# A change to a kernel

A Trainium2 kernel in Tile for eight cores. Each change is traced through the code before it is run; then its result is given, and at the end why.

## The inputs

From the reference program:

~~~python
D_MODEL = 1024
BATCH = 1
SEQ = 256
DEPTH = 2
CONV_DIM = 512
CONV_WIDTH = 31
SB_HEADS = 8
SB_HEAD_DIM = 64
SB_DIM = SB_HEADS * SB_HEAD_DIM
SB_BLOCK = 128
GLA_HEADS = 4
GLA_DK = 128
GLA_DV = 128
GLA_KDIM = GLA_HEADS * GLA_DK
GLA_VDIM = GLA_HEADS * GLA_DV
GLA_GATE_RANK = 16
GLA_GATE_TAU = 16.0
GLA_CHUNK = 64
N_BRANCH = 3
IN_SIZES = (2 * CONV_DIM, 3 * SB_DIM, GLA_KDIM, GLA_KDIM, GLA_VDIM, GLA_VDIM, GLA_GATE_RANK, N_BRANCH * D_MODEL)
IN_COLS = 2 * CONV_DIM + 3 * SB_DIM + 2 * GLA_KDIM + 2 * GLA_VDIM + GLA_GATE_RANK + N_BRANCH * D_MODEL
D_FF = 2816
N_EXPERTS = 8
TOP_K = 2
D_FF_EXPERT = 3584
N_ADA = 6
EPS = 1e-6
kernel_name = 'hybrid_gated_conv_stickbreak_gla_moe'
_drawn_inputs = setup_float32
def setup_float32(seed: int = 0) -> dict:
    key = jax.random.key(0)
    ks = iter(jax.random.split(key, 40))
    def nrm(shape, scale):
        return jax.random.normal(next(ks), shape, jnp.float32) * scale
    def gain(shape):
        return 1.0 + nrm(shape, 0.02)
    L = DEPTH
    ND = (DEPTH + 1) // 2
    NM = DEPTH // 2
    return {
        'x': nrm((BATCH, SEQ, D_MODEL), 1.0),
        'c': nrm((BATCH, D_MODEL), 1.0),
        'ada_w': nrm((L, D_MODEL, N_ADA * D_MODEL), 0.5 * D_MODEL ** -0.5),
        'ada_b': nrm((L, N_ADA * D_MODEL), 0.02),
        'mix_pre_g': gain((L, D_MODEL)),
        'mix_post_g': gain((L, D_MODEL)),
        'ffn_pre_g': gain((L, D_MODEL)),
        'ffn_post_g': gain((L, D_MODEL)),
        'w_in': nrm((L, D_MODEL, IN_COLS), D_MODEL ** -0.5),
        'gla_a2': nrm((L, GLA_GATE_RANK, GLA_KDIM), GLA_GATE_RANK ** -0.5),
        'gla_a_b': nrm((L, GLA_KDIM), 0.02),
        'conv_dw': nrm((L, CONV_WIDTH, CONV_DIM), CONV_WIDTH ** -0.5),
        'conv_dw_b': nrm((L, CONV_DIM), 0.02),
        'conv_ln_g': gain((L, CONV_DIM)),
        'conv_ln_b': nrm((L, CONV_DIM), 0.02),
        'gla_norm_g': gain((L, GLA_VDIM)),
        'w_conv_out': nrm((L, CONV_DIM, D_MODEL), CONV_DIM ** -0.5),
        'w_sb_out': nrm((L, SB_DIM, D_MODEL), SB_DIM ** -0.5),
        'w_gla_out': nrm((L, GLA_VDIM, D_MODEL), GLA_VDIM ** -0.5),
        'w_o': nrm((L, D_MODEL, D_MODEL), D_MODEL ** -0.5),
        'ffn_w_gate': nrm((ND, D_MODEL, D_FF), D_MODEL ** -0.5),
        'ffn_w_up': nrm((ND, D_MODEL, D_FF), D_MODEL ** -0.5),
        'ffn_w_down': nrm((ND, D_FF, D_MODEL), D_FF ** -0.5),
        'router_w': nrm((NM, D_MODEL, N_EXPERTS), D_MODEL ** -0.5),
        'moe_w_gate': nrm((NM, N_EXPERTS, D_MODEL, D_FF_EXPERT), D_MODEL ** -0.5),
        'moe_w_up': nrm((NM, N_EXPERTS, D_MODEL, D_FF_EXPERT), D_MODEL ** -0.5),
        'moe_w_down': nrm((NM, N_EXPERTS, D_FF_EXPERT, D_MODEL), D_FF_EXPERT ** -0.5),
    }
def setup_float32(seed=0):
    import zlib
    import numpy as np
    out = dict(_drawn_inputs(seed))
    spreads = {}
    factors = {'mix_post_g': 2.83,
     'ffn_post_g': 4.062,
     'gla_a_b': 8.0,
     'conv_dw_b': 4.358,
     'conv_ln_g': 3.386,
     'gla_norm_g': 8.0}
    for name, (base, spread) in spreads.items():
        noise = np.random.default_rng([zlib.crc32(name.encode()), seed]).standard_normal(out[name].shape)
        drawn = base * np.exp(spread * noise) if base else spread * noise
        out[name] = __import__('jax').numpy.asarray(drawn.astype(out[name].dtype))
    for name, factor in factors.items():
        out[name] = (out[name] * factor).astype(out[name].dtype)
    return out
def setup_inputs():
    return {k: jnp.asarray(v).astype(jnp.bfloat16) for k, v in setup_float32(0).items()}
~~~

## The kernel

This version passes the check below. Parts that the changes do not touch are left out, as marked.

~~~python
from concourse import mybir
import concourse.bass as bass
F32 = mybir.dt.float32
BF = mybir.dt.bfloat16
H16 = mybir.dt.float16
AF = mybir.ActivationFunctionType
OP = mybir.AluOpType
AXL = mybir.AxisListType
AX = ("core_a", "core_b", "hbm")
HD = ("core_a", "core_b")
G8 = [list(range(8))]
EPS = 1e-6
def input_shard_spec():
    return {
        "ada_w": (None, None, AX),
        "ada_b": (None, AX),
        "gla_a2": (None, None, HD),
        "gla_a_b": (None, HD),
        "conv_dw": (None, None, AX),
        "conv_dw_b": (None, AX),
        "conv_ln_g": (None, AX),
        "conv_ln_b": (None, AX),
# ... lines 23 to 34 left out
def bc_mid(ap, n):
    p, f = ap.shape
    return ap.unsqueeze(1).broadcast_to([p, n, f])
def bc_last(ap, n):
    p, f = ap.shape
    return ap.unsqueeze(2).broadcast_to([p, f, n])
def kernel(tc, ins, outs):
    nc = tc.nc
    V, A, P, PE = nc.vector, nc.scalar, nc.gpsimd, nc.tensor
# ... lines 44 to 53 left out
    def ps(name, dt=F32, w=512):
        return psp.tile([128, w], dt, name=name, tag="bank")
    def dyn(w, base, width, stride):
        return w[:, bass.ds(pid * stride + base, width)].rearrange("(k p) f -> p k f", p=128)
    phase = [None, []]
    dep = mybir.DependencyInfo(mybir.DependencyClass.NoSync, mybir.DependencyReason.DATA)
    def after(r, *qs):
        for q in qs:
            tc.add_manual_dep(r.ins, q.ins.name, dep, reason="order")
        return r
    def busy(n, r):
        pw = ps("warm")
        for _ in range(n):
            r = after(PE.matmul(pw[:, 0:256], lhsT=idh[:], rhs=iof[:].rearrange("p a s -> p (a s)"), start=True, stop=True), r)
        return r
    def ACT(o, i, f, **kw):
        r = A.activation(o, i, f, **kw)
        if f in (AF.Exp, AF.Ln, AF.Tanh) and phase[0] is not None:
            tc.add_manual_dep(r.ins, phase[0].ins.name, dep, reason="table phase")
            phase[1].append(r)
        return r
    def set_phase(nm):
        p = A.preload_act_table_set(nm)
        for r in phase[1]:
            tc.add_manual_dep(p.ins, r.ins.name, dep, reason="table phase")
        phase[0], phase[1] = p, []
    def sigmoid(o, x):
        V.tensor_scalar_max(o, x, -80.0)
        ACT(o, o, AF.Exp, scale=-1.0)
        ACT(o, o, AF.Ln, bias=1.0)
        ACT(o, o, AF.Exp, scale=-1.0)
    def sig_mul(o, e, x):
        V.tensor_scalar_add(e, e, 1.0)
        V.reciprocal(e, e)
        V.tensor_tensor(o, x, e, OP.mult)
    def rsqrt(o, i, eps, scale=1.0):
        ACT(o, i, AF.Ln, bias=eps, scale=scale)
        ACT(o, o, AF.Exp, scale=-0.5)
    set_phase("natural_log_exp_and_others")
    zer = cst.tile([8, 512], H16, name="zer")
    V.memset(zer[:], 0.0)
    epst = cst.tile([128, 3], F32, name="epst")
    for i, v in enumerate((EPS, 1024 * EPS, 128 * EPS)):
        V.memset(epst[:, i:i + 1], v)
    onesf = cst.tile([128, 128], F32, name="onesf")
    V.memset(onesf[:], 1.0)
    negones = wk.tile([128, 128], F32, name="negones", tag="t1k", bufs=14)
    V.memset(negones[:], -1.0)
    idf = cst.tile([128, 128], F32, name="idf")
    P.affine_select(out=idf[:], in_=onesf[:], pattern=[[-1, 128]], compare_op=OP.is_equal, fill=0.0, base=0, channel_multiplier=1)
    idb = cst.tile([128, 128], BF, name="idb")
    V.tensor_copy(idb[:], idf[:])
    idh = cst.tile([128, 128], H16, name="idh")
    consts = [V.tensor_copy(idh[:], idf[:])]
    msk = cst.tile([128, 128], F32, name="msk")
    P.affine_select(out=msk[:], in_=onesf[:], pattern=[[1, 128]], compare_op=OP.is_gt, fill=0.0, base=0, channel_multiplier=-1)
    mneg = cst.tile([128, 128], BF, name="mneg")
    V.tensor_scalar(mneg[:], msk[:], 30000.0, -30000.0, OP.mult, OP.add)
    nu = cst.tile([128, 128], F32, name="nu")
    P.affine_select(out=nu[:], in_=negones[:], pattern=[[-1, 128]], compare_op=OP.is_ge, fill=0.0, base=0, channel_multiplier=1)
    nuh = cst.tile([128, 128], H16, name="nuh")
    consts.append(V.tensor_copy(nuh[:], nu[:]))
    noh = cst.tile([128, 128], H16, name="noh")
    V.memset(noh[:], -1.0)
    mg = cst.tile([128, 128], F32, name="mg")
    P.affine_select(out=mg[:], in_=onesf[:], pattern=[[1, 128]], compare_op=OP.is_ge, fill=0.0, base=0, channel_multiplier=-1)
    P.memset(mg[0:64, 64:128], 0.0)
    mgb = cst.tile([8, 8], BF, name="mgb")
    V.tensor_copy(mgb[:], mg[0:8, 0:8])
    smk = cst.tile([128, 256], F32, name="smk")
    V.memset(smk[:], 1.0)
    V.memset(smk[:].rearrange("p (n c) -> p n c", n=4)[:, :, 0:1], 0.0)
    sel = cst.tile([128, 2], F32, name="sel")
# ... lines 127 to 129 left out
    sel8 = cst.tile([128, 8, 2], F32, name="sel8")
# ... lines 131 to 133 left out
    selt = cst.tile([16, 128], F32, name="selt")
    consts.append(V.tensor_copy(selt[:], pst[0:16, 0:128]))
    ioi = cst.tile([128, 129], mybir.dt.int32, name="ioi")
    P.iota(ioi[:, 0:128], pattern=[[1, 128]], base=1, channel_multiplier=0)
    P.iota(ioi[:, 128:129], pattern=[[0, 1]], base=1, channel_multiplier=1)
    iof = cst.tile([128, 2, 128], H16, name="iof")
    V.tensor_copy(iof[:, 0, :], ioi[:, 0:128])
    V.tensor_scalar_add(iof[:, 1, :], iof[:, 0, :], 128.0)
    iop = cst.tile([128, 4], F32, name="iop")
# ... lines 143 to 145 left out
    onesh = cst.tile([8, 128], H16, name="onesh")
    V.memset(onesh[:], 1.0)
    rowsA = cst.tile([20, 128], BF, name="rowsA")
    nc.sync.dma_start(out=rowsA[0:8, :], in_=ins["c"].rearrange("o (k p) -> (o k) p", p=128))
    nc.scalar.dma_start(out=rowsA[8:20, :], in_=ins["ada_b"].rearrange("l (k p) -> (l k) p", p=128))
    xt = wk.tile([128, 2, 1024], BF, name="xt", tag="pt")
    for j in range(2):
        nc.sync.dma_start(out=xt[:, j, :], in_=ins["x"][0, 128 * j:128 * j + 128, :])
    xo = wk.tile([32, 1024], BF, name="xo", tag="pr2")
    rows = cst.tile([64, 128], BF, name="rows")
    rows2 = cst.tile([72, 128], BF, name="rows2")
# ... lines 157 to 159 left out
    rows3 = cst.tile([2, 128], BF, name="rows3")
    a2b = cst.tile([16, 2, 128], BF, name="a2b")
    P.dma_start(out=rows3[:], in_=ins["gla_a_b"][:, :])
    for i, n in enumerate(["mix_pre_g", "mix_post_g", "ffn_pre_g", "ffn_post_g"]):
        P.dma_start(out=rows[16 * i:16 * i + 16, :], in_=ins[n].rearrange("l (k p) -> (l k) p", p=128))
    P.dma_start(out=a2b[:], in_=ins["gla_a2"].rearrange("l r c -> r l c"))
    rwb = cst.tile([128, 8, 8], BF, name="rwb")
    def small_loads():
        nc.sync.dma_start(out=xo[:], in_=ins["x"][0][bass.ds(pid * 32, 32), :])
    adaw = [None, None]
    flight, budget, gate, lastmm = [], [3.5], [None], [None]
    sync_dep = mybir.DependencyInfo(mybir.DependencyClass.Sync, mybir.DependencyReason.DATA)
    def LD(out, in_):
        r = nc.sync.dma_start(out=out, in_=in_)
        if gate[0] is not None:
            tc.add_manual_dep(r.ins, gate[0].ins.name, sync_dep, reason="load window")
        if phase[0] is not None:
            kb = 2
            for q in out.shape:
                kb *= q
            kb *= (2 if out.shape[-1] < 256 else 1) / 340e3
            i, left = len(flight) - 1, budget[0] - kb
            while i >= 0 and left >= flight[i][1]:
                left -= flight[i][1]
                i -= 1
            if i >= 0:
                tc.add_manual_dep(r.ins, flight[i][0].ins.name, sync_dep, reason="few bytes in flight")
            flight.append((r, kb))
        return r
    def block(kind):
        if kind == "a":
            return wp.tile([128, 7168], BF, name="blka", tag="blka", bufs=5)
        return wp.tile([128, 5120], BF, name="blkb", tag="blkb", bufs=4)
    def part(b, o, *dims):
        n = 1
        for q in dims:
            n *= q
        v = b[:, o:o + n]
        if len(dims) == 2:
            return v.rearrange("p (a f) -> p a f", a=dims[0])
        return v.rearrange("p (a c f) -> p a c f", a=dims[0], c=dims[1])
    def load_ada(l):
        adaw[l] = part(block("a"), 0, 8, 768)
        src = ins["ada_w"][l].rearrange("(k p) f -> p k f", p=128)
        for h in range(2):
            LD(adaw[l][:, 4 * h:4 * h + 4, :], src[:, 4 * h:4 * h + 4, :])
    W = [dict(), dict()]
    def load_mixer(l):
# ... lines 208 to 212 left out
        def mk(nm, shape):
            if nm in ("wlr", "wo"):
                return wp.tile(shape, BF, name=nm, tag=nm, bufs=1)
            n = 1
            for q in shape[1:]:
                n *= q
            w = "b" if nm in ("wgt", "wco", "wsg") else "a"
            d["n" + w] += n
            return part(d[w], d["n" + w] - n, *shape[1:])
# ... lines 222 to 225 left out
    def load_mixer_lr(l):
        w, d, mk = ins["w_in"][l], W[l], W[l]["mk"]
        d["lr"] = mk("wlr", [128, 8, 80])
        LD(d["lr"][:, :, 0:64], dyn(w, 4096, 64, 64))
        LD(d["lr"][:, :, 64:80], w[:, 4608:4624].rearrange("(k p) f -> p k f", p=128))
    def load_mixer_k(l):
        w, d, hd, mk = ins["w_in"][l], W[l], pid // 2, W[l]["mk"]
        d["qk"] = mk("wqk", [128, 8, 128])
        LD(d["qk"][:, :, 0:64], dyn(w, 1024, 64, 64))
        LD(d["qk"][:, :, 64:128], dyn(w, 1536, 64, 64))
        d["gk"] = mk("wgk", [128, 8, 128])
        LD(d["gk"][:], w[:, bass.ds(hd * 128 + 3072, 128)].rearrange("(k p) f -> p k f", p=128))
        d["gq"] = mk("wgq", [128, 8, 128])
        LD(d["gq"][:], w[:, bass.ds(hd * 128 + 2560, 128)].rearrange("(k p) f -> p k f", p=128))
    def load_mixer_v(l):
        w, d, hd, mk = ins["w_in"][l], W[l], pid // 2, W[l]["mk"]
        d["v"] = mk("wv", [128, 8, 192])
        LD(d["v"][:, :, 0:64], dyn(w, 2048, 64, 64))
        LD(d["v"][:, :, 64:128], dyn(w, 3584, 64, 64))
        oth = hd * 256 + 64 - pid * 64
        LD(d["v"][:, :, 128:192], w[:, bass.ds(nc.snap(oth + 3584, min_val=3584, max_val=4032), 64)].rearrange("(k p) f -> p k f", p=128))
    def load_gates(l, cs=(0, 1, 2)):
        w, d = ins["w_in"][l], W[l]
        if 0 in cs:
            d["gt"] = d["mk"]("wgt", [128, 8, 3, 128])
        for c in cs:
            LD(d["gt"][:, :, c, :], dyn(w, 4624 + 1024 * c, 128, 128))
    def load_outs(l, parts=(0, 1)):
        d = W[l]
        if 0 not in parts:
            d["o"] = d["mk"]("wo", [128, 8, 128])
            LD(d["o"][:], ins["w_o"][l].rearrange("(k p) f -> p k f", p=128))
            return
        d["co"] = d["mk"]("wco", [128, 8, 128])
        src = ins["w_conv_out"][l].rearrange("(r c) f -> c r f", c=64)
        LD(d["co"][0:64], src)
        d["sg"] = d["mk"]("wsg", [128, 8, 128])
        LD(d["sg"][0:64], ins["w_sb_out"][l].rearrange("(r c) f -> c r f", c=64))
        LD(d["sg"][64:128], ins["w_gla_out"][l].rearrange("(r c) f -> c r f", c=64))
        if 1 not in parts:
            return
        d["o"] = d["mk"]("wo", [128, 8, 128])
        LD(d["o"][:], ins["w_o"][l].rearrange("(k p) f -> p k f", p=128))
    def load_ffn(n):
        d = W[0]
        if n == "gate":
            d["fa"] = block("a")
        if n != "down":
            d[n] = part(d["fa"], 2816 * (n == "up"), 8, 352)
            LD(d[n][:], ins["ffn_w_" + n][0].rearrange("(k p) f -> p k f", p=128))
            return
        d["down"] = part(block("b"), 0, 3, 1024)
        wd = ins["ffn_w_down"][0]
        LD(d["down"][:, 0:2, :], wd[0:256].rearrange("(k p) f -> p k f", p=128))
        LD(d["down"][0:96, 2, :], wd[256:352])
    MOE = []
    def load_gu(e, b=None, halves=(0, 1)):
        if 0 in halves:
            gu = part(block("a") if b is None else b, 0, 8, 896)
        else:
            gu = GU[e]
        one = e if isinstance(e, int) else bass.ds(e, 1)
        flat = lambda w: w if isinstance(e, int) else w.rearrange("o k f -> (o k) f")
        sg = flat(ins["moe_w_gate"][0, one]).rearrange("(k p) f -> p k f", p=128)
        su = flat(ins["moe_w_up"][0, one]).rearrange("(k p) f -> p k f", p=128)
        for h in halves:
            ks = slice(4 * h, 4 * h + 4)
            LD(gu[:, ks, 0:448], sg[:, ks, :])
            LD(gu[:, ks, 448:896], su[:, ks, :])
        if isinstance(e, int):
            GU[e] = gu
        return gu
    def load_dn(e, ps_=(0, 1)):
        dn = part(block("b"), 0, 4, 1024) if not isinstance(e, int) or DN[e] is None else DN[e]
        wd = ins["moe_w_down"][0, e] if isinstance(e, int) else ins["moe_w_down"][0, bass.ds(e, 1)].rearrange("o k f -> (o k) f")
        if 1 in ps_:
            (V if isinstance(e, int) and e in (1, 2) else P).memset(dn[64:128, 3, :], 0.0)
        w = 512 if isinstance(e, int) and e == 7 else 1024
        for c in range(0, 1024, w):
            cs = slice(c, c + w)
            if 0 in ps_:
                LD(dn[:, 0:2, cs], wd[0:256, cs].rearrange("(k p) f -> p k f", p=128))
            if 1 in ps_:
                LD(dn[:, 2, cs], wd[256:384, cs])
                LD(dn[0:64, 3, cs], wd[384:448, cs])
        if isinstance(e, int):
            DN[e] = dn
        return dn
    GU, DN = [None] * 8, [None] * 8
    load_ada(0)
# ... lines 316 to 318 left out
    vec = cst.tile([128, 84], F32, name="vec")
# ... lines 320 to 324 left out
    ce = cst.tile([128, 8], F32, name="ce")
    ce_i = ACT(ce[:], cT, AF.Exp, scale=-1.0)
    cond = cst.tile([128, 8], F32, name="cond")
    sig_mul(cond[:], ce[:], cT)
    chl = cst.tile([128, 8, 2], H16, name="chl")
    V.tensor_copy(chl[:, :, 0], cond[:])
    chl_i = V.tensor_tensor(chl[:, :, 1], cond[:], chl[:, :, 0], OP.subtract)
    def gather(ev, mine, pattern, kind="repeat"):
        with tc.collective(replica_groups=G8, shared_outs=[ev], sems=1) as cc:
            (r,) = cc.sems
            inc = cc.remote_dma_broadcast_einops(ev, mine, remote_sem=r, **{kind: pattern})
            cc.wait_inc(r, inc, acquire=[ev])
    def gather2(ev, mine, pattern, kind="repeat"):
        with tc.collective(replica_groups=G8, shared_outs=list(ev), sems=len(ev)) as cc:
            inc = [cc.remote_dma_broadcast_einops(e, m, remote_sem=q, **{kind: pattern}) for e, m, q in zip(ev, mine, cc.sems)]
            for e, i, q in zip(ev, inc, cc.sems):
                cc.wait_inc(q, i, acquire=[e])
    a2f = cst.tile([16, 2, 128], F32, name="a2f")
    def late_vectors():
# ... lines 344 to 347 left out
        vec2 = cst.tile([128, 72], F32, name="vec2")
        V.tensor_copy(vec2[:], prt2[:, 0:72])
        hvec2 = cst.tile([128, 72], F32, name="hvec2")
        hv_i.append(V.tensor_scalar_mul(hvec2[:], vec2[:], 0.5))
        gng = cst.tile([128, 2], F32, name="gng")
# ... lines 353 to 358 left out
    MOD = [None, None]
    def ada(l):
# ... lines 361 to 366 left out
        m0 = wk.tile([128, 6], F32, name=f"m0_{l}")
# ... lines 368 to 372 left out
        mod = cst.tile([128, 8, 6], F32, name=f"mod{l}")
        gather(mod[:], m0[:], "R p f -> S p R f")
        MOD[l] = mod
    def modulations(l):
# ... lines 377 to 382 left out
        for nm, sc, gi in (("am", 8, 0), ("af", 32, 2)):
            t = cst.tile([128, 8], F32, name=f"{nm}{l}")
            ADA0.append(V.scalar_tensor_tensor(t[:], m[:, sc:sc + 8], 1.0, g(gi), OP.add, OP.mult))
            d[nm] = t[:]
            t2 = cst.tile([128, 8], F32, name=f"{nm}x{l}")
            later += [ADA0[-1], V.tensor_scalar_mul(t2[:], t[:], 32.0)]
            d[nm + "32"] = t2[:]
        for nm, sc, gi in (("gm", 16, 1), ("gf", 40, 3)):
            t = cst.tile([128, 8], F32, name=f"{nm}{l}")
# ... lines 392 to 395 left out
    DG = []
    def build_dg(l):
        dg = cst.tile([128, 31, 128], BF, name="dg", tag="dg")
        for j in range(0, 31, 4):
            n = min(4, 31 - j)
            (V if l == 0 and j >= 20 else P).tensor_tensor(dg[:, j:j + n, :], bc_mid(idf[:], n), bc_last(hvec2[:, 31 * l + j:31 * l + j + n], 128), OP.mult)
        DG.append(dg)
    ss = wk.tile([128, 2], F32, name="ss")
    xq = wk.tile([128, 2, 1024], F32, name="xq", tag="big")
    rs0 = wk.tile([128, 2], F32, name="rs0")
# ... lines 406 to 408 left out
    rsd = wk.tile([128, 2, 128], F32, name="rsd", tag="t1k", bufs=14)
    rhl = wk.tile([128, 2, 2, 128], H16, name="rhl")
# ... lines 411 to 419 left out
    hT = wk.tile([128, 2, 8, 4, 32], H16, name="hT", tag="hT", bufs=2)
# ... lines 421 to 423 left out
    X = cst.tile([128, 8, 32], F32, name="X")
# ... lines 425 to 446 left out
    def sub_norm(y, gp, a32, sh, l, nm):
        v = wk.tile([128, 4, 8, 32], F32, name="nv", tag="big")
        sr = wk.tile([128, 5, 32], F32, name="sr", tag="sr")
        def fold(c, i, q):
            return V.reduce_sum(sr[:, c], v[:, i, q].rearrange("p k t -> p t k"), axis=AXL.X)
        def total(dst, a, b):
            return PE.matmul(dst[:, 0:32 * (b - a)], lhsT=onesf[:], rhs=sr[:, a:b].rearrange("p i t -> p (i t)"), start=True, stop=True)
        r = P.tensor_tensor(v[:, 3], X[:], X[:], OP.mult)
        if nm != "f0":
            tc.add_manual_dep(r.ins, hc_i[0].ins.name, dep, reason="behind the rows")
        X2 = wk.tile([128, 8, 32], F32, name="X2", tag="X2")
        P.tensor_scalar_mul(X2[:], X[:], 2.0)
        Xa = wk.tile([128, 8, 32], F32, name="Xa", tag="Xa")
# ... lines 460 to 463 left out
        sX = wk.tile([128, 32], F32, name="sX", tag="sX")
        A.copy(sX[:], pX[:, 0:32])
        yg = wk.tile([128, 8, 32], F32, name="yg", tag="t1", bufs=2)
# ... lines 467 to 484 left out
        rs = wk.tile([128, 32], F32, name="rs", tag="rs", bufs=2)
        rq = wk.tile([128, 32], F32, name="rq", tag="rq")
        xa = wk.tile([128, 8, 32], F32, name="xa", tag="t1", bufs=2)
        P.tensor_tensor(xa[:], yg[:], bc_last(a32, 32), OP.mult)
        lg = wk.tile([128, 32], F32, name="lg", tag="lg")
# ... lines 490 to 492 left out
        s2 = wk.tile([128, 32], F32, name="s2", tag="rs2", bufs=2)
        s3 = wk.tile([128, 32], F32, name="s3", tag="rs3", bufs=2)
# ... lines 495 to 499 left out
        rs2 = wk.tile([128, 32], F32, name="rs2", tag="rs", bufs=2)
# ... lines 501 to 505 left out
        ho = cst.tile([128, 256], H16, name="ho", tag="ho", bufs=2)
# ... lines 507 to 512 left out
        h32 = cst.tile([128, 8, 32], F32, name="h32", tag="h32")
        V.tensor_tensor(h32[:], xa[:], bc_last(sh, 32), OP.add)
        return h32, ho
    def gather_h(hp):
        ho = hp[1]
        hh = wk.tile([128, 2, 8, 4, 32], H16, name="hT", tag="hT", bufs=2)
        gather2([hh[:, i].rearrange("p r k t -> p r (k t)") for i in range(2)], [ho[:, 128 * i:128 * i + 128] for i in range(2)], "R p f -> S p R f")
        return hh
    def mixer(l, hT):
        d = W[l]
        def proj(name, wt, M):
            pt = ps(name)
            pv = pt[0:M, 0:256].rearrange("p (r t) -> p r t", r=8)
            for k in range(8):
                lastmm[0] = PE.matmul(pv, lhsT=wt[:, k, :], rhs=hT[:, k // 4, :, k % 4, :], start=(k == 0), stop=(k == 7))
            return pt
        def wt(nm, shape, dt=F32, bufs=1):
            n = 1
            for q in shape[1:]:
                n *= q
            sh = {"hc": "pt", "me": "pr2"}.get(nm)
            if sh:
                return wk.tile(shape, dt, name=nm, tag=sh)
            if dt == F32 and n <= 256:
                return wk.tile(shape, dt, name=nm, tag="t1k", bufs=14)
            return wk.tile(shape, dt, name=nm, tag=nm, bufs=bufs)
        set_phase("exp_and_others")
        plr = proj(f"plr{l}", d["lr"], 80)
        if l:
            load_gu(1)
            load_dn(0)
        glr = wt("glr", [16, 256])
        A.copy(glr[:], plr[64:80, 0:256])
        tl = wt("tl", [64, 256])
        ACT(tl[:], plr[0:64, 0:256], AF.Tanh, scale=0.5)
        pag = proj(f"pag{l}", d["ag"], 128)
        tg = wt("tg", [64, 256])
        ACT(tg[:], pag[64:128, 0:256], AF.Tanh, scale=0.5)
        set_phase("natural_log_exp_and_others")
        Y = wt("Y", [128, 158], H16)
# ... lines 553 to 572 left out
        qT = wt("qT", [64, 256], H16)
        A.mul(qT[:], pqk[0:64, 0:256], 0.125)
        kT = wt("kT", [64, 256], H16)
# ... lines 576 to 581 left out
        c1 = wk.tile([128, 2, 128], F32, name="c1", tag="c1")
# ... lines 583 to 587 left out
        def zz(dst, stop):
            PE.matmul(dst[:, 0:256], lhsT=kT[:, 0:128], rhs=qT[:], start=True, stop=stop)
        zz(pz, True)
        PE.matmul(pz[:, 256:384], lhsT=kT[:, 128:256], rhs=qT[:, 128:256], start=True, stop=True)
        pgk = proj(f"pgk{l}", d["gk"], 128)
        ki = wt("ki", [128, 256])
# ... lines 594 to 600 left out
        r = V.tensor_copy(st[:], pst[0:2, 0:256])
        gate[0] = r
        if l == 0:
            budget[0] = 6.0
            load_ada(1)
            LD(rwb[:], in_=ins["router_w"][0].rearrange("(k p) e -> p k e", p=128))
        else:
            load_gu(2)
            load_dn(1, (0,))
        ste = wt("ste", [16, 256])
        gather(ste[:], st[:], "R p f -> S (R p) f")
        za = wt("za", [128, 384])
        after(ACT(za[:], pz[:, 0:384], AF.Abs), c1_i)
        ACT(za[:], za[:], AF.Exp, scale=-1.0)
        ACT(za[:], za[:], AF.Ln, bias=1.0)
        pgq = proj(f"pgq{l}", d["gq"], 128)
# ... lines 617 to 622 left out
        ket = wt("ket", [128, 2, 128])
# ... lines 624 to 626 left out
        nlf = nl[:].rearrange("p a t -> p (a t)")
# ... lines 628 to 638 left out
        sc = wt("sc", [128, 2, 128])
        V.tensor_tensor(sc[:], psc[:, 0:256].rearrange("p (j c) -> p j c", j=2), bc_mid(mg[:], 2), OP.mult)
        pvv = [ps(f"pvv{l}{j}") for j in range(2)]
        vs = wt("vs", [128, 2, 192])
        pb = ps(f"pb{l}")
        for j in range(2):
            for k in range(8):
                r = PE.matmul(pvv[j][:, 0:192], lhsT=hc[:, k, 128 * j:128 * j + 128], rhs=d["v"][:, k, :], start=(k == 0), stop=(k == 7))
                if j and not k:
                    after(r, pb_i)
            A.copy(vs[:, j, :], pvv[j][:, 0:192])
            if not j:
                pb_i = after(PE.matmul(pb[:, 0:256], lhsT=selt[:], rhs=ste[:], start=True, stop=True), r)
        dd = wt("dd", [128, 128])
        V.scalar_tensor_tensor(dd[:], pb[:, 0:128], -1.0 / 512, c1[:, 0, :], OP.mult, OP.add)
        msq = wt("msq", [128, 128])
        ACT(msq[:], pb[:, 0:128], AF.Square, scale=1.0 / 512)
        V.scalar_tensor_tensor(msq[:], pb[:, 128:256], 1.0 / 512, msq[:], OP.mult, OP.subtract)
        V.tensor_scalar_max(msq[:], msq[:], 0.0)
        rsqrt(msq[:], msq[:], epst[:, 0:1])
        V.scalar_tensor_tensor(dd[:], dd[:], vec2[:, 64 + l:65 + l], msq[:], OP.mult, OP.mult)
        le = wt("le", [128, 128])
        le_i = V.tensor_scalar(le[:], dd[:], vec2[:, 66 + l:67 + l], -80.0, OP.add, OP.max)
        ACT(le[:], le[:], AF.Exp, scale=-1.0)
        ACT(le[:], le[:], AF.Ln, bias=1.0)
        ACT(le[:], le[:], AF.Exp, scale=-1.0)
        pgs_ = [None] * 3
        def gate_mm(c, ks=range(8), behind=None):
            if 0 in ks:
                pgs_[c] = ps(f"pg{l}{c}")
            pv = pgs_[c][:, 0:256].rearrange("p (r t) -> p r t", r=8)
            for k in ks:
                r = PE.matmul(pv, lhsT=d["gt"][:, k, c, :], rhs=hT[:, k // 4, :, k % 4, :], start=(k == 0), stop=(k == 7))
                if behind is not None:
                    after(r, behind)
        gate_mm(0, range(3))
        S = []
        pda, pdb = ps(f"pda{l}"), ps(f"pdb{l}")
        pds = [pda[:, 0:128], pdb[:, 0:128], pda[:, 128:256]]
        for n in range(3):
            p0 = 64 * (n % 2)
            PE.matmul(pds[n], lhsT=ket[p0:p0 + 64, n // 2, :], rhs=vs[p0:p0 + 64, n // 2, 64:192], start=True, stop=True)
        for n in range(3):
            s = wt(f"S{n}", [128, 128])
            if n == 0:
                V.tensor_copy(s[:], pds[0])
            else:
                S_i = V.scalar_tensor_tensor(s[:], S[-1][:], ebp[:, 64 * n + 63:64 * n + 64], pds[n], OP.mult, OP.add)
            S.append(s)
        pp = ps(f"pp{l}")
        zz(pp, False)
        PE.matmul(pp[:, 0:128], lhsT=idb[:], rhs=mneg[:], start=False, stop=False)
        PE.matmul(pp[:, 0:256], lhsT=nuh[:], rhs=nlf[:, 0:256], start=False, stop=False)
        PE.matmul(pp[:, 128:256], lhsT=noh[:], rhs=nlf[:, 256:384], start=False, stop=True)
        pp2 = ps(f"pp2{l}")
        PE.matmul(pp2[:, 0:128], lhsT=kT[:, 128:256], rhs=qT[:, 128:256], start=True, stop=False)
        PE.matmul(pp2[:, 0:128], lhsT=idb[:], rhs=mneg[:], start=False, stop=False)
        PE.matmul(pp2[:, 0:128], lhsT=nuh[:], rhs=nlf[:, 256:384], start=False, stop=True)
        att = wt("att", [128, 384], H16)
        ACT(att[:, 0:256], pp[:, 0:256], AF.Exp)
        ACT(att[:, 256:384], pp2[:, 0:128], AF.Exp)
        osq = wt("osq", [128, 256])
        ors = wt("ors", [64, 256])
        ot = wt("ot", [64, 256])
        po = [ps(f"po{l}{j}") for j in range(2)]
        for j in range(2):
            PE.matmul(po[j][:, 0:128], lhsT=vs[:, j, 64:192], rhs=sc[:, j, :], start=True, stop=False)
        for n in range(1, 4):
            c0 = 64 * (n % 2)
            po_i = PE.matmul(po[n // 2][:, c0:c0 + 64], lhsT=S[n - 1][:], rhs=qd[:, 64 * n:64 * n + 64], start=False, stop=(n % 2 == 1))
        vsb = wt("vsb", [128, 2, 64], H16)
        V.tensor_copy(vsb[:], vs[:, :, 0:64])
        pso = ps(f"pso{l}")
        after(PE.matmul(pso[0:64, 0:256], lhsT=vsb[:, 0, :], rhs=att[:, 0:256], start=True, stop=False), po_i)
        PE.matmul(pso[0:64, 128:256], lhsT=vsb[:, 1, :], rhs=att[:, 256:384], start=False, stop=True)
        payc = wt("payc", [64, 256], H16)
        for h in range(2):
            hs = slice(64 * h, 64 * h + 64)
            r = after(V.scalar_tensor_tensor(payc[:, 128 * h:128 * h + 128], dd[hs], vec2[hs, 66 + l:67 + l], le[hs], OP.add, OP.mult), S_i)
        after(V.tensor_copy(pay[0:64, 0:256], pso[0:64, 0:256]), r)
        for j in range(2):
            cs = slice(128 * j, 128 * j + 128)
            ACT(osq[:, cs], po[j][:, 0:128], AF.Square)
            pon = ps(f"pon{l}{j}")
            pon_i = PE.matmul(pon[0:64, 0:128], lhsT=onesf[:, 0:64], rhs=osq[:, cs], start=True, stop=True)
            V.scalar_tensor_tensor(ot[:, cs], po[j][0:64, 0:128], gng[0:64, l:l + 1], sgg[:, cs], OP.mult, OP.mult)
            rsqrt(ors[:, cs], pon[0:64, 0:128], epst[0:64, 2:3])
            gate[0] = V.tensor_tensor(pay[64:128, cs], ot[:, cs], ors[:, cs], OP.mult)
        evc = wk.tile([64, 8, 256], H16, name="evc", tag="evc")
        ev = wk.tile([128, 2, 8, 128], H16, name="ev", tag="ev")
        gather2([evc[:], ev[:, 0], ev[:, 1]], [payc[:], pay[:, 0:128], pay[:, 128:256]], "R p f -> S p R f")
        if l == 0:
            load_ffn("gate")
        else:
            load_dn(2, (0,))
        set_phase("exp_and_others")
        eg3 = [wt(f"eg{c}", [128, 256]) for c in range(3)]
        for c in range(3):
            gate_mm(c, range(0 if c else 3, 8), pon_i)
            ACT(eg3[c][:], pgs_[c][:, 0:256], AF.Tanh, scale=0.5)
        set_phase("natural_log_exp_and_others")
        pco = ps(f"pco{l}")
        pyb, pyg = [[ps(f"{n}{l}{h}") for h in range(2)] for n in ("pyb", "pyg")]
        for r in range(8):
            fl = dict(start=(r == 0), stop=(r == 7))
            PE.matmul(pco[:, 0:256], lhsT=d["co"][0:64, r, :], rhs=evc[:, r, :], **fl)
        ma = wt("ma", [128, 256])
        V.scalar_tensor_tensor(ma[:], eg3[0][:], 1.0, pco[:, 0:256], OP.add, OP.mult)
        mb = wt("mb", [128, 256])
        mc = wt("mc", [128, 256])
        m16 = wt("m16", [128, 256], H16)
        for h in range(2):
            cs = slice(128 * h, 128 * h + 128)
            for r in range(8):
                fl = dict(start=(r == 0), stop=(r == 7))
                PE.matmul(pyb[h][:, 0:128], lhsT=d["sg"][0:64, r, :], rhs=ev[0:64, h, r, :], **fl)
                r_ = PE.matmul(pyg[h][:, 0:128], lhsT=d["sg"][64:128, r, :], rhs=ev[64:128, h, r, :], **fl)
            V.scalar_tensor_tensor(mb[:, cs], eg3[1][:, cs], 1.0, pyb[h][:, 0:128], OP.add, OP.mult)
            V.scalar_tensor_tensor(mc[:, cs], eg3[2][:, cs], 1.0, pyg[h][:, 0:128], OP.add, OP.mult)
            V.tensor_add(mb[:, cs], mb[:, cs], ma[:, cs])
            late[0] = V.tensor_add(m16[:, cs], mb[:, cs], mc[:, cs])
        me = wt("me", [128, 2, 8, 128], H16)
        py = [ps(f"py{l}{i}") for i in range(2)]
# ... lines 762 to 768 left out
        else:
            load_dn(1, (1,))
        gather2([me[:, i] for i in range(2)], [m16[:, 128 * i:128 * i + 128] for i in range(2)], "R p f -> S p R f")
        yo = wt("yo", [128, 8, 32])
        for i in range(2):
            for r in range(8):
                lastmm[0] = PE.matmul(py[i][:, 0:128], lhsT=d["o"][:, r, :], rhs=me[:, i, r, :], start=(r == 0), stop=(r == 7))
            gate[0] = A.mul(yo[:, 4 * i:4 * i + 4, :], py[i][:, 0:128].rearrange("p (s t) -> p s t", s=4), 0.5)
        ye = wt("ye", [128, 8, 32])
        gather(ye[:], yo[:], "R p S f -> S p R f", kind="rearrange")
# ... lines 779 to 782 left out
        else:
            load_gu(3)
            load_dn(2, (1,))
            load_dn(3, (0,))
        return ye
    def evac(pt, banks):
        for k in range(8):
            src = banks[k // 2][:, 256 * (k % 2):256 * (k % 2) + 256].rearrange("p (s t) -> p s t", s=8)
            if k % 2:
                gate[0] = V.tensor_scalar_mul(pt[:, :, k, :], src, 0.5)
            else:
                A.mul(pt[:, :, k, :], src, 0.5)
    def exchange(pt, nm):
        pr = wk.tile([128, 2, 8, 128], H16, name="pr", tag="pr2")
        last = lastmm[0]
        gather2([pr[:, i] for i in range(2)], [pt[:, :, 4 * i:4 * i + 4, :].rearrange("p s k t -> p s (k t)") for i in range(2)], "R p S f -> S p R f", kind="rearrange")
        acc = [ps(f"acc_{nm}{i}") for i in range(2)]
        for _ in range(10):
            PE.matmul(acc[0][:, 0:256], lhsT=idh[:], rhs=pt[:, 7], start=True, stop=True)
        for i in range(2):
            for r in range(8):
                lastmm[0] = PE.matmul(acc[i][:, 0:128], lhsT=idh[:], rhs=pr[:, i, r, :], start=(r == 0), stop=(r == 7))
        lastmm[0] = last
        return [a[:, 0:128].rearrange("p (k t) -> p k t", k=4) for a in acc]
    def ffn(hT):
        d = W[0]
        set_phase("exp_and_others")
        act = wk.tile([128, 3, 256], H16, name="act", tag="hs", bufs=2)
        for i, M in enumerate((128, 128, 96)):
            pg, pu = ps(f"fg{i}"), ps(f"fu{i}")
            for pt, wn in ((pg, "gate"), (pu, "up")):
                pv = pt[0:M, 0:256].rearrange("p (r t) -> p r t", r=8)
                for k in range(8):
                    lastmm[0] = PE.matmul(pv, lhsT=d[wn][:, k, 128 * i:128 * i + M], rhs=hT[:, k // 4, :, k % 4, :], start=(k == 0), stop=(k == 7))
            if i == 0:
                load_mixer_k(1)
# ... lines 819 to 821 left out
            e = wk.tile([128, 256], F32, name="fe", tag="th", bufs=2)
            ACT(e[0:M], pg[0:M, 0:256], AF.Tanh, scale=0.5)
            V.scalar_tensor_tensor(e[0:M], e[0:M], 1.0, pg[0:M, 0:256], OP.add, OP.mult)
            late[0] = V.tensor_tensor(act[0:M, i, :], e[0:M], pu[0:M, 0:256], OP.mult)
        banks = [ps(f"fd{b}") for b in range(4)]
        for m in range(8):
            dst = banks[m // 2][:, 256 * (m % 2):256 * (m % 2) + 256]
            for i, M in enumerate((128, 128, 96)):
                lastmm[0] = PE.matmul(dst, lhsT=d["down"][0:M, i, 128 * m:128 * m + 128], rhs=act[0:M, i, :], start=(i == 0), stop=(i == 2))
        pt = wk.tile([128, 8, 8, 32], H16, name="pt", tag="pt", bufs=1)
        evac(pt, banks)
# ... lines 833 to 837 left out
    def route(hl, ho, idle):
# ... lines 839 to 845 left out
        mx = wk.tile([32, 8], F32, name="mx")
        V.max(mx[:], pl[0:32, 0:8])
        nm1 = wk.tile([32, 1], F32, name="nm1")
        V.tensor_scalar_mul(nm1[:], mx[:, 0:1], -1.0)
        ex = wk.tile([32, 8], F32, name="ex")
        ACT(ex[:], pl[0:32, 0:8], AF.Exp, bias=nm1[:])
        cmb = wk.tile([32, 8], F32, name="cmb")
        den = wk.tile([32, 1], F32, name="den")
        gate[0] = V.scalar_tensor_tensor(cmb[:], pl[0:32, 0:8], mx[:, 1:2], ex[:], OP.is_ge, OP.mult, accum_out=den[:])
# ... lines 855 to 858 left out
        ct = wk.tile([8, 32], F32, name="ct")
        ct_i = V.tensor_copy(ct[:], pct[0:8, 0:32])
        return ct, ct_i
    def token_rows(ho, nm, tag):
        hr = wk.tile([32, 1024], H16, name=nm, tag=tag, bufs=1 + (tag == "th"))
        pr_ = [ps(f"{nm}_ps{i}", H16, 1024) for i in range(2)]
        for k in range(8):
            PE.transpose(pr_[k // 4][0:32, 128 * (k % 4):128 * (k % 4) + 128], ho[:, 32 * k:32 * k + 32], idh[:])
        A.copy(hr[:, 0:512], pr_[0][0:32, 0:512])
        lastmm[0] = V.tensor_copy(hr[:, 512:1024], pr_[1][0:32, 0:512])
        return hr
    def share_rows(hr, nm):
        htok = wk.tile([128, 2, 1024], H16, name=nm, tag="hT", bufs=2)
        with tc.collective(replica_groups=G8, shared_outs=[htok[:]], sems=1) as cc:
            (r,) = cc.sems
            inc = 0
            for j in range(2):
                inc += cc.remote_dma_broadcast_einops(htok[:, j, :], hr[16 * j:16 * j + 16, :], remote_sem=r, repeat="R p f -> S (R p) f")
            cc.wait_inc(r, inc, acquire=[htok[:]])
        return htok
    def moe(h32, ho):
        ET = mybir.EngineType
        INR = "counts are clamped to 1..128, and the offsets are sums of counts of 512 places"
        I32 = mybir.dt.int32
        ys = wk.tile([128, 8, 640], H16, name="ys", tag="ys")
        P.memset(ys[:], 0.0)
        acts = [wk.tile([128, 4, 128], BF, name=f"mact{i}") for i in range(2)]
        for a in acts:
            V.memset(a[64:128, 3, :], 0.0)
        hl = wk.tile([128, 8, 32], H16, name="hl")
        V.tensor_tensor(hl[:], h32[:], ho[:].rearrange("p (k t) -> p k t", k=8), OP.subtract)
        hr = token_rows(ho, "hr", "th")
        htok = wk.tile([128, 2, 1024], H16, name="htok", tag="hT", bufs=2)
        call = wk.tile([8, 8, 32], F32, name="call")
        pgs = [ps(f"mpg{i}") for i in range(2)]
        pus = [ps(f"mpu{i}") for i in range(2)]
        def zero(r, *ts):
            for t in ts:
                after(PE.matmul(t[:], lhsT=zer[:, 0:128], rhs=zer[:], start=True, stop=True), r)
# ... lines 898 to 905 left out
        def behind(r):
            tc.add_manual_dep(r.ins, ct_i.ins.name, dep, reason="behind the routing")
        xh = wk.tile([128, 256], H16, name="xh")
# ... lines 909 to 911 left out
        gow = wk.tile([128, 1], F32, name="gow")
        behind(V.tensor_scalar_mul(gow[:], MOD[1]["gf"][:, bass.ds(pid, 1)], 1.0 / 32))
        nhalf = wk.tile([128, 2], F32, name="nhalf")
        P.memset(nhalf[:], -0.5)
        gdi = wk.tile([128, 128], F32, name="gdi", tag="th", bufs=2)
# ... lines 917 to 919 left out
        gpr = wk.tile([128, 128], F32, name="gpr")
# ... lines 921 to 923 left out
        mk_ = wk.tile([8, 256], BF, name="mk_")
        V.tensor_single_scalar(mk_[:], callf, 0.0, op=OP.is_gt)
        budget[0] = 7.0
        gate[0] = ct_i
        load_gu(4)
        load_dn(3, (1,))
        load_gu(5, wk.tile([128, 7168], BF, name="gu5", tag="gu5"))
        prk = ps("prk")
        PE.matmul(prk[0:8, 0:256], lhsT=mgb[:], rhs=mk_[:], start=True, stop=True)
        rk = wk.tile([8, 256], F32, name="rk")
        A.copy(rk[:], prk[0:8, 0:256])
        cum = wk.tile([8, 256], F32, name="cum")
        V.tensor_tensor_scan(cum[:], onesf[0:8, 0:1].broadcast_to([8, 256]), mk_[:], 0.0, OP.mult, OP.add)
        posp = wk.tile([8, 2, 8, 16], F32, name="posp")
# ... lines 938 to 943 left out
        posT = wk.tile([128, 16], F32, name="posT")
        V.tensor_copy(posT[:], pt_[:, 0:16])
        nn = wk.tile([8, 2], F32, name="nn")
# ... lines 947 to 951 left out
        ofs = wk.tile([8, 4], F32, name="ofs")
# ... lines 953 to 958 left out
        ints = wk.tile([1, 25], I32, name="ints")
# ... lines 960 to 963 left out
        gs_ = wk.tile([8, 256], F32, name="gs_")
# ... lines 965 to 967 left out
        r4 = wk.tile([8, 4, 256], H16, name="r4")
        G = wk.tile([128, 2, 8, 128], BF, name="G")
        Sc = wk.tile([128, 4, 256], H16, name="Sc")
        bc = wk.tile([128, 2, 512], H16, name="bc")
        shp = [None] * 8
        def mm(out, lhsT, rhs, e, dyn_, **kw):
            if not dyn_:
                return PE.matmul(out, lhsT=lhsT, rhs=rhs, **kw)
            reg, mv_ = shp[e]
            r = PE.matmul(out.shape_from_register(reg), lhsT=lhsT, rhs=rhs.shape_from_register(reg), **kw)
            tc.add_manual_dep(r.ins, mv_.ins.name, dep, reason="token count of the expert")
            return r
        def make_G(e, b):
            for j in range(2):
                r = V.tensor_scalar(G[:, j, e, :], iof[:, b, :], posT[:, 8 * j + e:8 * j + e + 1], None, OP.is_equal)
                if e:
                    tc.add_manual_dep(r.ins, ints_i.ins.name, dep, reason="behind the counts")
        def pick(e, phs, dyn_):
            hs = wk.tile([128, 8, 128], BF, name="hs", tag="hs", bufs=2)
            for h in range(2):
                ph = phs[h]
                for k in range(4):
                    for j in range(2):
                        c0 = 512 * h + 128 * k
                        lastmm[0] = mm(ph[:, 128 * k:128 * k + 128], htok[:, j, c0:c0 + 128], G[:, j, e, :], e, dyn_, start=(j == 0), stop=(j == 1))
                dst = hs[:, 4 * h:4 * h + 4, :].rearrange("p k s -> p (k s)")
                A.copy(dst, ph[:])
            return hs
        act_i = [None]
        def gate_up(e, gu, hs, pg, pu, dyn_):
# ... lines 998 to 1001 left out
            th = wk.tile([128, 512], F32, name="th", tag="th", bufs=2)
# ... lines 1003 to 1008 left out
            return act
        def down(e, dn, act, pds, off, dyn_):
            for h in range(2):
                pd = pds[h]
# ... lines 1013 to 1024 left out
        pds = [ps(f"mpd{i}") for i in range(2)]
# ... lines 1026 to 1028 left out
        for c in range(2):
            mc = wk.tile([8, 256], F32, name="mc_", tag="mc_", bufs=2)
# ... lines 1031 to 1036 left out
        one = PE.to_reg(1)
# ... lines 1038 to 1069 left out
        for b in range(4):
            s2_ = wk.tile([128, 256], H16, name="s2_", bufs=2)
# ... lines 1072 to 1088 left out
        recv = wk.tile([128, 4, 8, 128], H16, name="recv", tag="gu5")
        pyt = [ps("pyt0"), ps("pyt1")]
        yt = wk.tile([128, 4, 128], H16, name="yt")
# ... lines 1092 to 1103 left out
        mine = wk.tile([128, 130], F32, name="mine")
        mih = mine[:, 0:128].bitcast(H16)
        junk = wk.tile([128, 2, 128], F32, name="junk", tag="th", bufs=2)
# ... lines 1107 to 1109 left out
        fe = wk.tile([128, 9, 130], F32, name="fe_", tag="ys")
        P.memset(fe[:, 8, 128:130], EPS)
        gather(fe[:, 0:8, :], mine[:], "R p f -> S p R f")
        s2 = wk.tile([128, 2], F32, name="ls2")
        V.reduce_sum(s2[:], fe[:, :, 128:130].rearrange("p r c -> p c r"), axis=AXL.X)
        P.tensor_tensor(s2[:], s2[:], nhalf[:], OP.pow)
        fo = wk.tile([128, 2, 8, 128], BF, name="fo")
        fo1 = wk.tile([128, 8, 128], H16, name="fo1", tag="hs", bufs=2)
# ... lines 1118 to 1144 left out
~~~

## The check

Each version is built for the chip and then run in the instruction-level simulator with its race detector on. The run must end, and the outputs must be finite and agree with the reference within bounds. A version can fail by a data race, a semaphore race, a deadlock, NaN or inf, wrong values, a read of memory that it has not written, or a refusal by the build. The simulator fills memory that was never written with NaN and refuses most reads of bytes that still belong to an earlier tile. Tile gives a tile its slot at its first write; tiles of one tag take their slots in the order in which the code first writes them, while other ready work may be reordered; a deadlock over slots is found when the kernel is built.

## Change 1, to the kernel above

~~~diff
--- before.py
+++ after.py
@@ -167,7 +167,7 @@
     def small_loads():
         nc.sync.dma_start(out=xo[:], in_=ins["x"][0][bass.ds(pid * 32, 32), :])
     adaw = [None, None]
-    flight, budget, gate, lastmm = [], [3.5], [None], [None]
+    flight, budget, gate, lastmm = [], [6.0], [None], [None]
     sync_dep = mybir.DependencyInfo(mybir.DependencyClass.Sync, mybir.DependencyReason.DATA)
     def LD(out, in_):
         r = nc.sync.dma_start(out=out, in_=in_)
@@ -295,11 +295,11 @@
         if isinstance(e, int):
             GU[e] = gu
         return gu
-    def load_dn(e, ps_=(0, 1)):
+    def load_dn(e, ps_=(0, 1, 2)):
         dn = part(block("b"), 0, 4, 1024) if not isinstance(e, int) or DN[e] is None else DN[e]
         wd = ins["moe_w_down"][0, e] if isinstance(e, int) else ins["moe_w_down"][0, bass.ds(e, 1)].rearrange("o k f -> (o k) f")
-        if 1 in ps_:
-            (V if isinstance(e, int) and e in (1, 2) else P).memset(dn[64:128, 3, :], 0.0)
+        if 2 in ps_:
+            (V if isinstance(e, int) and e == 2 else P).memset(dn[64:128, 3, :], 0.0)
         w = 512 if isinstance(e, int) and e == 7 else 1024
         for c in range(0, 1024, w):
             cs = slice(c, c + w)
@@ -541,6 +541,7 @@
         if l:
             load_gu(1)
             load_dn(0)
+            load_dn(1, (2,))
         glr = wt("glr", [16, 256])
         A.copy(glr[:], plr[64:80, 0:256])
         tl = wt("tl", [64, 256])
@@ -601,9 +602,7 @@
         r = V.tensor_copy(st[:], pst[0:2, 0:256])
         gate[0] = r
         if l == 0:
-            budget[0] = 6.0
             load_ada(1)
-            LD(rwb[:], in_=ins["router_w"][0].rearrange("(k p) e -> p k e", p=128))
         else:
             load_gu(2)
             load_dn(1, (0,))
@@ -662,19 +661,20 @@
         ACT(le[:], le[:], AF.Exp, scale=-1.0)
         ACT(le[:], le[:], AF.Ln, bias=1.0)
         ACT(le[:], le[:], AF.Exp, scale=-1.0)
-        pgs_ = [None] * 3
-        def gate_mm(c, ks=range(8), behind=None):
-            if 0 in ks:
-                pgs_[c] = ps(f"pg{l}{c}")
-            pv = pgs_[c][:, 0:256].rearrange("p (r t) -> p r t", r=8)
-            for k in ks:
+        pga = ps(f"pga{l}")
+        pgb = ps(f"pgb{l}")
+        def gate_mm(a, b, behind=None):
+            for i in range(a, b):
+                c, k = i // 8, i % 8
+                pv = (pga, pga, pgb)[c][:, 256 * (c % 2):256 * (c % 2) + 256].rearrange("p (r t) -> p r t", r=8)
                 r = PE.matmul(pv, lhsT=d["gt"][:, k, c, :], rhs=hT[:, k // 4, :, k % 4, :], start=(k == 0), stop=(k == 7))
                 if behind is not None:
                     after(r, behind)
-        gate_mm(0, range(3))
+            return r
+        gate_mm(0, 4)
         S = []
-        pda, pdb = ps(f"pda{l}"), ps(f"pdb{l}")
-        pds = [pda[:, 0:128], pdb[:, 0:128], pda[:, 128:256]]
+        pda = ps(f"pda{l}")
+        pds = [pda[:, 0:128], pgb[:, 256:384], pda[:, 128:256]]
         for n in range(3):
             p0 = 64 * (n % 2)
             PE.matmul(pds[n], lhsT=ket[p0:p0 + 64, n // 2, :], rhs=vs[p0:p0 + 64, n // 2, 64:192], start=True, stop=True)
@@ -690,25 +690,25 @@
         PE.matmul(pp[:, 0:128], lhsT=idb[:], rhs=mneg[:], start=False, stop=False)
         PE.matmul(pp[:, 0:256], lhsT=nuh[:], rhs=nlf[:, 0:256], start=False, stop=False)
         PE.matmul(pp[:, 128:256], lhsT=noh[:], rhs=nlf[:, 256:384], start=False, stop=True)
-        pp2 = ps(f"pp2{l}")
-        PE.matmul(pp2[:, 0:128], lhsT=kT[:, 128:256], rhs=qT[:, 128:256], start=True, stop=False)
-        PE.matmul(pp2[:, 0:128], lhsT=idb[:], rhs=mneg[:], start=False, stop=False)
-        PE.matmul(pp2[:, 0:128], lhsT=nuh[:], rhs=nlf[:, 256:384], start=False, stop=True)
+        pp2 = pp[:, 256:384]
+        PE.matmul(pp2, lhsT=kT[:, 128:256], rhs=qT[:, 128:256], start=True, stop=False)
+        PE.matmul(pp2, lhsT=idb[:], rhs=mneg[:], start=False, stop=False)
+        PE.matmul(pp2, lhsT=nuh[:], rhs=nlf[:, 256:384], start=False, stop=True)
         att = wt("att", [128, 384], H16)
-        ACT(att[:, 0:256], pp[:, 0:256], AF.Exp)
-        ACT(att[:, 256:384], pp2[:, 0:128], AF.Exp)
+        ACT(att[:], pp[:, 0:384], AF.Exp)
         osq = wt("osq", [128, 256])
         ors = wt("ors", [64, 256])
         ot = wt("ot", [64, 256])
         po = [ps(f"po{l}{j}") for j in range(2)]
+        pso, pon = ps(f"pso{l}"), ps(f"pon{l}")
         for j in range(2):
-            PE.matmul(po[j][:, 0:128], lhsT=vs[:, j, 64:192], rhs=sc[:, j, :], start=True, stop=False)
+            po_i = PE.matmul(po[j][:, 0:128], lhsT=vs[:, j, 64:192], rhs=sc[:, j, :], start=True, stop=False)
         for n in range(1, 4):
             c0 = 64 * (n % 2)
+            gate_mm((0, 4, 10, 12)[n], (0, 10, 12, 14)[n], po_i)
             po_i = PE.matmul(po[n // 2][:, c0:c0 + 64], lhsT=S[n - 1][:], rhs=qd[:, 64 * n:64 * n + 64], start=False, stop=(n % 2 == 1))
         vsb = wt("vsb", [128, 2, 64], H16)
         V.tensor_copy(vsb[:], vs[:, :, 0:64])
-        pso = ps(f"pso{l}")
         after(PE.matmul(pso[0:64, 0:256], lhsT=vsb[:, 0, :], rhs=att[:, 0:256], start=True, stop=False), po_i)
         PE.matmul(pso[0:64, 128:256], lhsT=vsb[:, 1, :], rhs=att[:, 256:384], start=False, stop=True)
         payc = wt("payc", [64, 256], H16)
@@ -719,10 +719,9 @@
         for j in range(2):
             cs = slice(128 * j, 128 * j + 128)
             ACT(osq[:, cs], po[j][:, 0:128], AF.Square)
-            pon = ps(f"pon{l}{j}")
-            pon_i = PE.matmul(pon[0:64, 0:128], lhsT=onesf[:, 0:64], rhs=osq[:, cs], start=True, stop=True)
+            pon_i = PE.matmul(pon[0:64, cs], lhsT=onesf[:, 0:64], rhs=osq[:, cs], start=True, stop=True)
             V.scalar_tensor_tensor(ot[:, cs], po[j][0:64, 0:128], gng[0:64, l:l + 1], sgg[:, cs], OP.mult, OP.mult)
-            rsqrt(ors[:, cs], pon[0:64, 0:128], epst[0:64, 2:3])
+            rsqrt(ors[:, cs], pon[0:64, cs], epst[0:64, 2:3])
             gate[0] = V.tensor_tensor(pay[64:128, cs], ot[:, cs], ors[:, cs], OP.mult)
         evc = wk.tile([64, 8, 256], H16, name="evc", tag="evc")
         ev = wk.tile([128, 2, 8, 128], H16, name="ev", tag="ev")
@@ -730,12 +729,14 @@
         if l == 0:
             load_ffn("gate")
         else:
-            load_dn(2, (0,))
+            load_dn(2, (0, 2))
         set_phase("exp_and_others")
-        eg3 = [wt(f"eg{c}", [128, 256]) for c in range(3)]
-        for c in range(3):
-            gate_mm(c, range(0 if c else 3, 8), pon_i)
-            ACT(eg3[c][:], pgs_[c][:, 0:256], AF.Tanh, scale=0.5)
+        gate_mm(14, 24, pon_i)
+        eg = wt("eg", [128, 512])
+        ACT(eg[:], pga[:], AF.Tanh, scale=0.5)
+        eg2 = wt("eg2", [128, 256])
+        ACT(eg2[:], pgb[:, 0:256], AF.Tanh, scale=0.5)
+        eg3 = [eg[:, 0:256], eg[:, 256:512], eg2[:]]
         set_phase("natural_log_exp_and_others")
         pco = ps(f"pco{l}")
         pyb, pyg = [[ps(f"{n}{l}{h}") for h in range(2)] for n in ("pyb", "pyg")]
@@ -743,7 +744,7 @@
             fl = dict(start=(r == 0), stop=(r == 7))
             PE.matmul(pco[:, 0:256], lhsT=d["co"][0:64, r, :], rhs=evc[:, r, :], **fl)
         ma = wt("ma", [128, 256])
-        V.scalar_tensor_tensor(ma[:], eg3[0][:], 1.0, pco[:, 0:256], OP.add, OP.mult)
+        V.scalar_tensor_tensor(ma[:], eg3[0], 1.0, pco[:, 0:256], OP.add, OP.mult)
         mb = wt("mb", [128, 256])
         mc = wt("mc", [128, 256])
         m16 = wt("m16", [128, 256], H16)
@@ -783,7 +784,7 @@
         else:
             load_gu(3)
             load_dn(2, (1,))
-            load_dn(3, (0,))
+            load_dn(3, (0, 2))
         return ye
     def evac(pt, banks):
         for k in range(8):
@@ -819,6 +820,7 @@
                 load_mixer_v(1)
                 load_gates(1)
                 load_outs(1, (0,))
+                LD(rwb[:], in_=ins["router_w"][0].rearrange("(k p) e -> p k e", p=128))
             e = wk.tile([128, 256], F32, name="fe", tag="th", bufs=2)
             ACT(e[0:M], pg[0:M, 0:256], AF.Tanh, scale=0.5)
             V.scalar_tensor_tensor(e[0:M], e[0:M], 1.0, pg[0:M, 0:256], OP.add, OP.mult)
~~~

### Trace

1. Inventory in diff order.
   - `budget` starts at 6.0 instead of 3.5: only the pacing edges in `LD`.
   - `load_dn` gains part 2, which owns the memset of `dn[64:128, 3, :]`; expert 1's memset moves from V to P.
   - Mixer start for `l=1`: `load_dn(1, (2,))`, tag blkb.
   - `l == 0` branch: the budget line and the load of `rwb` are removed.
   - Gates: three banks become `pga` (c=0 and c=1) and `pgb` (c=2), and `gate_mm(a, b)` indexes 24 matmuls.
   - `pds[1]` moves from `pdb` to `pgb[:, 256:384]`.
   - `pp2` becomes `pp[:, 256:384]`, with one Exp over 384 columns.
   - Gate matmuls are placed between the `po` matmuls; `pso` and `pon` are created early.
   - `pon` is one tile with two column halves.
   - `load_dn(2, (0, 2))` and `load_dn(3, (0, 2))`.
   - Two Tanh calls into `eg` (new tag, 2 KiB) and `eg2` (t1k).
   - `eg3` entries are already slices; `ma` uses `eg3[0]`.
   - `rwb` is loaded in `ffn` at `i == 0`.

2. Budget. Could 6.0 create a cycle? `LD` adds edges only to `gate[0]` and to earlier entries of `flight`. A load of half of `ada_w` is 128·4·768·2 = 786432 bytes, about 2.3 units, so a larger budget selects an earlier predecessor or none. The edges still point backwards, and data ordering never rested on them.

3. Parts of `load_dn`. Is each padding block zeroed exactly once, before use?
   - Expert 0: `load_dn(0)` takes the default (0, 1, 2).
   - Expert 1: (2,), (0,), (1,).
   - Expert 2: (0, 2), then (1,).
   - Expert 3: (0, 2), then (1,) in `moe`.

   `DN[e] = dn` is set after the first call, so the later calls reuse the tile. The DMA writes `dn[0:64, 3, cs]` and the memset writes partitions 64 to 127, so they do not overlap. Calls for experts 4 to 7 are in lines left out; with the default argument they zero as before.

4. Slots of blkb, 4 buffers. Does the earlier first write of DN1 deadlock? First writes so far: the mixer 0 block (its 3072+1024+1024 = 5120 columns), `down` and the mixer 1 block, then DN0, then DN1. DN1 is the fifth and needs the mixer 0 block, whose last readers are the layer 0 `pco`, `pyb` and `pyg` matmuls, none of which depends on layer 1. DN2 takes the slot of `down`, last read in `ffn`. DN3 takes the mixer 1 block, read before `gather2` of `me`. The order DN0, DN1, DN2, DN3 is unchanged. P's memset of bf16 in SBUF at partition 64 has the same form as before. No cycle.

5. `rwb`. Who writes it before the first read? The new writer is in `ffn`, between the two mixers. The router belongs to `route`, used for the second layer's experts; its body is partly left out. On the printed lines no read of `rwb` precedes `ffn`. The load's destination shape [128, 8, 8] is unchanged.

6. Gate indices by hand.
   - `gate_mm(0, 4)`: c=0, k=0..3, start at k=0.
   - n=1: 4..9, which is c=0 k=4..7, then c=1 k=0,1.
   - n=2: 10, 11, which is c=1 k=2,3.
   - n=3: 12, 13, which is c=1 k=4,5.
   - Last call: 14..23, which is c=1 k=6,7 and c=2 k=0..7.

   All 24 occur once and in order. Columns: c=0 `pga[0:256]`, c=1 `pga[256:512]`, c=2 `pgb[0:256]`.

7. Written bits of `pga`. The PSUM page of the Trainium skill says that a start matmul clears the bits of the whole 2 KiB bank on the quadrants it writes. Does c=1 k=0 cut c=0 off mid-sum? It comes after c=0 k=7 (i=7, then i=8), so c=0 is finished, and only bits are cleared, not data. Between i=3 and i=4 the matmuls go to `pda`, `pgb`, `pp` and `po`: other banks. Closed, if the scheduler keeps that order.

8. Is the order kept when one group's operands come later? For `pp`, the nuh matmul waits for `nlf`, while the start of `pp2` needs only `kT` and `qT`. Hoisted ahead, it would clear the bits and turn an add into an overwrite. Two TensorE accesses to one bank of a tensor get queue order from Tile's bank tracker. The unchanged `ffn` exercises it: `banks[m // 2]` holds m=0 and m=1, m=0 with i=2 waits for `act[:, 2]`, and m=1 with i=0 is a start matmul ready earlier; a hoist there would lose m=0's sum. So the sequence in `pp` holds: columns 0:256 finish at the noh matmul, then 256:384 starts and accumulates twice.

9. `pp` operands. `zz` has K=64, idb, nuh and noh have K=128, and `pp2` starts with K=64 at row 0. Do different row tiles meet in one bank? The TensorE page of the Trainium skill ties overlapping tiles to non-conflicting row groups; K=64 at row 0 and K=128 share row groups 0 and 1, so they do not run together. `att[:]` and `pp[:, 0:384]` both have 384 columns, all written.

10. `pds`. n=0 and n=2 use partitions 0:64 of `ket` and go to `pda`; n=1 uses partitions 64:128 and goes to `pgb`, so row tiles 0 and 64 do not share a bank. The next write to `pgb` is c=2 k=0, with K=128 sharing rows with n=1. Does it reach the bank while V still reads `pds[1]` for S1? It follows `pon_i` of j=1, which needs `osq` of `po[1]`, which accumulates the matmul using `S[1]`. So S1 was finished, and `pds[1]` read, before then; Tile's cross-engine bank tracking gives the same edge. Clearing bits there harms nothing.

11. `po`. The start matmuls write `po[0]` and `po[1]`; n=1 adds columns 64:128 of `po[0]`, n=2 and n=3 the two halves of `po[1]`. The interposed gates write `pga` only. `po_i` is now defined before the first `gate_mm(4, 10, po_i)`, and all edges point backwards.

12. `pon`. j=0 writes columns 0:128, ACT's Ln reads them, then PE starts on 128:256 of that bank. Collision or loss? The Ln precedes the second matmul in the trace, and a PE and ACT pair on one bank is serialised. The data of j=0 would survive the clear anyway.

13. PSUM slots. First writes after `pb` and `pvv`: pga, pda, pgb, pp, po0, po1, pso, pon, which is eight. The pool's count is left out; the chip has 8 banks. pga and pgb wait for `pon_i`; pda is released by the S chain, pp by Exp and pso by the copy into `pay`, none needing `pon`. `pb` and `pvv` are released by V and ACT operations that need nothing later. `pco` and the rest come after the Tanh reads in program order, and no earlier release needs them.

14. Tanh. `pga[:]` is 512 columns, all written by c=0 and c=1; `pgb[:, 0:256]` by c=2. `eg` is F32 with n=512, so it gets its own tag at 2048 bytes per partition, while two t1k requests vanish. The growth is small and the total cannot be formed. `eg3[1][:, cs]` gives columns 256:384 and 384:512 of `eg`, the second gate. The ACT phase edges still bracket both calls.

15. Weighing. No certain fault was met. The riskiest new access is the start of `pp2` in the bank of `pp`, closed by Tile's queue order within a bank, as the `ffn` banks show. Residual doubt lies in 2 KiB of SBUF and in load calls in lines left out. The forecast is a pass.

Verdict before the run: it passes the check (chance of passing: 88 in 100).

### Result

The version passed the check.

## Why change 1 passed

A near version failed with a data race:

~~~text
concourse.bass_interp.WorkerRaceCondition: Worker process crashed during simulation: 1 (exit code 1), 2 (exit code 1), 3 (exit code 1), 4 (exit code 1), 5 (exit code 1), 6 (exit code 1), 7 (exit code 1), 8 (exit code 1)
[cut]
~~~

From that version to this one:

~~~diff
--- before.py
+++ after.py
@@ -675,5 +675,5 @@
         S = []
         pda = ps(f"pda{l}")
-        pds = [pda[:, 128 * n:128 * n + 128] for n in range(3)]
+        pds = [pda[:, 0:128], pgb[:, 256:384], pda[:, 128:256]]
         for n in range(3):
             p0 = 64 * (n % 2)
~~~

The place most likely to break is the set of three state matmuls. With `p0 = 64 * (n % 2)` they contract over partitions 0:64, 64:128 and 0:64, so n=1 sits in another row tile than n=0 and n=2. The TensorE page says matmuls in distinct row groups run concurrently, and the PSUM page says that different row tiles may not access one bank at the same time and that software must keep them apart. Tile gives two TensorE instructions queue order only, which does not cover row tiles.

`pds = [pda[:, 0:128], pgb[:, 256:384], pda[:, 128:256]]` sends n=1 to another bank. The near version had `pda[:, 128 * n:128 * n + 128]`, all three in the one bank of `pda`, and it ended in a data race. The printed message names no pair; since this line is the only difference, the likely pair is n=1 with n=0 or n=2.

Within `pda`, n=0 and n=2 share rows. In `pgb`, the neighbours are K=128 gate matmuls covering every row group. The other newly shared banks, `pga`, `pp` and `pon`, hold finished groups in sequence, with all row tiles starting at row 0.

The trace in hindsight. The deciding step is 10: "row tiles 0 and 64 do not share a bank", which is exactly what the near version violated.

Step 13's "need nothing later" holds on the printed lines: `pb` is read by V and ACT for `dd` and `msq`, and `pvv` by the copies into `vs`. Step 2's "786432 bytes, about 2.3 units" recounts: 128·4·768·2 = 786432, over 340e3 gives 2.31.



Steps 3, 5 and 13 leaned on left-out lines: the loads of experts 4 to 7, the body of `route`, and the pool's bank count. The pass settles those doubts for the check, along with the SBUF space for `eg`. It does not settle them for a chip.

To carry over. When small matmuls are packed into shared PSUM banks, compare the start partitions of their operands and their tiling modes: matmuls in different row tiles of one tiling mode that write one bank × quadrant need different banks, or a wait or an explicit drain between them, because queue order on TensorE does not separate them.
